# A change to a kernel

A Trainium2 kernel in Tile. Each change is traced through the code before it is run; then its result is given, and at the end why.

## The inputs

From the reference program:

~~~python
D_MODEL = 2048
BATCH = 1
SEQ = 512
DEPTH = 1
N_META = 16
CONV_K = 4
GDN_HEADS = 8
GDN_DK = 128
GDN_DV = 128
GDN_CHUNK = 64
GLA_HEADS = 4
GLA_DK = 128
GLA_DV = 256
GLA_CHUNK = 16
GLA_GATE_RANK = 16
GLA_GATE_NORMALIZER = 16.0
GDN_QK = GDN_HEADS * GDN_DK
GDN_V = GDN_HEADS * GDN_DV
GLA_QK = GLA_HEADS * GLA_DK
GLA_V = GLA_HEADS * GLA_DV
MIX_WIDTH = GDN_V + GLA_V
D_FF = -(-8 * D_MODEL // (3 * 256)) * 256
IN_SPLITS = (2 * GDN_QK + GDN_V, GDN_V, GDN_HEADS, GDN_HEADS, GLA_QK, GLA_QK, GLA_V, GLA_V, GLA_GATE_RANK)
D_IN = sum(IN_SPLITS)
IN_OFFSETS = tuple(int(i) for i in np.cumsum(IN_SPLITS)[:-1])
NORM_EPS = 1e-6
kernel_name = "hybrid_gdn_gla_meta_block"
_first_inputs = setup_inputs
_narrow_inputs = setup_inputs
~~~

The reference program's inputs, by name, type and shape:

~~~text
x: float32 [1, 512, 2048]
meta_tokens: float32 [16, 2048]
attn_norm_w: float32 [1, 2048]
w_in: float32 [1, 2048, 7200]
gdn_conv_w: float32 [1, 4, 3072]
gdn_a_log: float32 [1, 8]
gdn_dt_bias: float32 [1, 8]
gdn_norm_w: float32 [1, 128]
gla_gate_w2: float32 [1, 16, 512]
gla_gate_b: float32 [1, 512]
gla_norm_w: float32 [1, 256]
w_out: float32 [1, 2048, 2048]
ffn_norm_w: float32 [1, 2048]
w_gate: float32 [1, 2048, 5632]
w_up: float32 [1, 2048, 5632]
w_down: float32 [1, 5632, 2048]
final_norm_w: float32 [2048]
~~~

## The kernel

This version passes the check below. Parts that the changes do not touch are left out, as marked.

~~~python
from contextlib import ExitStack
import concourse.bass as bass
import concourse.tile as tile
from concourse import mybir
from concourse.masks import make_identity
from concourse._compat import with_exitstack
F32 = mybir.dt.float32
F32R = mybir.dt.float32r
I32 = mybir.dt.int32
AF = mybir.ActivationFunctionType
ALU = mybir.AluOpType
AX = mybir.AxisListType.X
PSUM = bass.MemoryType.PSUM
DRAM = bass.MemoryType.DRAM
P = 128
D = 2048
KT = D // P
NM = 16
T = 512
NT = T // P
L = NM + T
HL = L // 2
DFF = 5632
EPS = 1e-6
GH, DK = 8, 128
LH = 4
O_Q, O_K, O_V, O_Z, O_A = 0, 1024, 2048, 3072, 4096
O_LQ, O_LK, O_LV, O_LR, O_LO = 4112, 4624, 5136, 6160, 7184
NCH = 5
AR = 18
TB = 18
RAW = 3
WB = 2
HOP = 2
LEV = 4
CS = [NM] + [P] * 4
CO = [0] + [NM + P * i for i in range(4)]
# ... lines 38 to 42 left out
):
    nc = tc.nc
    V, A, G, PE, SP = nc.vector, nc.scalar, nc.gpsimd, nc.tensor, nc.sync
    mm = PE.matmul
    LN_EXP = "natural_log_exp_and_others"
    def pool(stack, name, **kw):
        return stack.enter_context(tc.tile_pool(name=name, bufs=kw.pop("bufs", 1), **kw))
# ... lines 50 to 52 left out
    psM = pool(ctx, "psM", bufs=4, space=PSUM)
# ... lines 54 to 59 left out
    def pd(name):
        return psD.tile([P, 512], F32, name=name, tag="d")
    def pm(name):
        return psM.tile([P, 512], F32, name=name, tag="m")
    def ta(name, w=L):
        return ar.tile([P, 536], F32, name=name, tag="a")[:, 0:w]
    def tb(name, dt=F32):
        return mx.tile([P, 2, P], dt, name=name, tag="b", bufs=TB)
    def two(ap):
        return ap.rearrange("p (h c) -> p h c", h=2)
    def flat(ap):
        return ap.rearrange("p a b -> p (a b)")
    tasks = []
    def tick():
        for t in list(tasks):
            t[1] -= 1
            if t[1] <= 0:
                step(t)
    def step(t):
        try:
            t[1] = next(t[0]) or 1
        except StopIteration:
            tasks.remove(t)
    def spawn(gen):
        tasks.append([gen, 1])
    def drain():
        while tasks:
            tick()
    flags = set()
    def until(f):
        while f not in flags:
            yield 1
    granules = []
    state = {"dma": 0, "split": 0}
    def fetch(i):
        while state["dma"] <= min(i, len(granules) - 1):
            g = granules[state["dma"]]
            g["raw"] = wp.tile([P, g["kk"], g["cols"]], F32, name="raw", tag="raw", bufs=RAW)
            for ap, c in g["loads"]:
                SP.dma_start(out=g["raw"][:, :, c:c + ap.shape[-1]], in_=ap)
            state["dma"] += 1
    def split(i):
        while state["split"] <= min(i, len(granules) - 1):
            fetch(state["split"])
            g = granules[state["split"]]
            raw = g.pop("raw")
            h = wp.tile([P, g["kk"], g["cols"]], F32R, name="wh", tag="wh", bufs=WB)
            l = wp.tile([P, g["kk"], g["cols"]], F32R, name="wl", tag="wl", bufs=WB)
            A.copy(out=h, in_=raw)
            V.tensor_tensor(out=l, in0=raw, in1=h.bitcast(F32), op=ALU.subtract)
            g["w"] = (h, l)
            state["split"] += 1
    def run_granules(a, b):
        for i in range(a, b):
            g = granules[i]
            split(i)
            fetch(i + RAW)
            first = True
            for u in g["units"]:
                u(*g["w"])
                if first:
                    split(i + 1)
                    first = False
                tick()
            g.pop("w")
            if g["after"]:
                g["after"]()
    A.preload_act_table_set(LN_EXP)
    ident = const.tile([P, P], F32, name="ident")
    make_identity(nc, ident)
    ones = const.tile([P, P], F32, name="ones")
    V.memset(ones, 1.0)
    eps_c = const.tile([P, 1], F32, name="eps_c")
    V.memset(eps_c, EPS)
    eps_q = const.tile([P, 1], F32, name="eps_q")
    V.memset(eps_q, EPS * DK)
    one_c = const.tile([P, 1], F32, name="one_c")
    V.memset(one_c, 1.0)
    colA = const.tile([P, P], F32, name="colA")
    colB = const.tile([P, 8], F32, name="colB")
    rowsA, rowsB = mx.tile([P, P], F32, name="rowsA"), tb("rowsB")
# ... lines 141 to 144 left out
    mt = [mx.tile([P, 4, 2, P], F32, name="nt", tag="nt", bufs=2).rearrange("p a b c -> p (a b c)") for _ in range(2)]
# ... lines 146 to 150 left out
    tri = const.tile([P, P], F32, name="tri")
    su = const.tile([P, P], F32, name="su")
    suR = const.tile([P, P], F32R, name="suR")
    onesR = const.tile([P, P], F32R, name="onesR")
    hi64 = const.tile([P, 1], F32, name="hi64")
    rowm = const.tile([P, NCH], F32, name="rowm")
    bd32 = const.tile([P, P], F32, name="bd32")
    lm = {s: const.tile([P, 64], F32, name=f"lm{s}") for s in (1, 2, 4, 8, 16, 32, 64)}
    y0 = const.tile([102, 11, 32], F32, name="y0")
    alog_b = const.tile([P, GH], F32, name="alog_b")
    dtb_b = const.tile([P, GH], F32, name="dtb_b")
    w2_sb = const.tile([NM, LH * DK], F32, name="w2_sb")
    z64s = [mx.tile([P, 2, P], F32, name=f"z64_{i}") for i in range(2)]
    z128s = [mx.tile([P, 2, P], F32, name=f"z128_{i}") for i in range(2)]
    ntms = [mx.tile([32, 2, 32], F32, name=f"ntm{i}") for i in range(2)]
    def t_consts():
        G.affine_select(out=tri, in_=ones, pattern=[[1, P]], compare_op=ALU.is_ge, fill=0.0, base=0,
                        channel_multiplier=-1)
        G.tensor_tensor(out=su, in0=ones, in1=tri, op=ALU.subtract)
        V.memset(hi64, 0.0)
        V.memset(hi64[64:128], 1.0)
        V.memset(rowm, 1.0)
        V.memset(rowm[:, 0:1], 0.0)
        V.memset(rowm[0:NM, 0:1], 1.0)
        G.tensor_copy(out=suR, in_=su)
        G.tensor_copy(out=onesR, in_=ones)
        for t in z64s + z128s + ntms:
            G.memset(t, 0.0)
        yield 2
        def blocks(dst, step, w):
            n, m = dst.shape[1:]
            G.affine_select(out=dst, in_=ones[:, 0:n * m].rearrange("p (n m) -> p n m", m=m),
                            pattern=[[-step, n], [0, m]], compare_op=ALU.is_ge, fill=0.0, base=0, channel_multiplier=1)
            G.affine_select(out=dst, in_=dst, pattern=[[step, n], [0, m]], compare_op=ALU.is_ge, fill=0.0,
                            base=w - 1, channel_multiplier=-1)
        blocks(bd32.rearrange("p (n m) -> p n m", m=32), 32, 32)
        yield 4
        for s in (1, 2, 4, 8, 16, 32, 64):
            blocks(lm[s].rearrange("p (n s) -> p n s", s=s), 2 * s, s)
            yield 4
        V.memset(rowsB, 0.0)
        SP.dma_start(out=rowsB[0:1], in_=gdn_w)
        SP.dma_start(out=rowsB[1:3], in_=gla_w.rearrange("o (r c) -> (o r) c", c=P))
        SP.dma_start(out=rowsB[3:7], in_=gate_b.rearrange("o (r c) -> (o r) c", c=P))
        SP.dma_start(out=alog_b, in_=a_log[0].partition_broadcast(P))
        SP.dma_start(out=dtb_b, in_=dt_bias[0].partition_broadcast(P))
        SP.dma_start(out=w2_sb, in_=w2[0])
        idd = dram.tile([33, 32], F32, name="idd", tag="idd", bufs=1)
        SP.dma_start(out=idd[0:32, :], in_=ident[0:32, 0:32])
        SP.dma_start(out=idd[32:33, :], in_=ident[64:65, 0:32])
        yield 8
        for g in range(3):
            SP.dma_start(out=y0[34 * g:34 * g + 34],
                         in_=idd.rearrange("(i g) c -> g i c", g=3)[g].partition_broadcast(34))
        cps = pm("cps")
        PE.transpose(out=cps[:, 0:P], in_=rowsB, identity=ident)
        V.tensor_copy(out=colB, in_=cps[:, 0:8])
        flags.add("consts")
    def rstd_of(dst, ssq, n):
        A.activation(out=dst, in_=ssq, func=AF.Ln, bias=eps_c[0:ssq.shape[0]], scale=1.0 / n)
        A.activation(out=dst, in_=dst, func=AF.Exp, scale=-0.5)
    def row_bcast(dst, cols, dg):
        n, t = cols.shape
        dg = dg[0:n, 0:t * n].rearrange("p (t n) -> p t n", n=n)
        V.tensor_tensor(out=dg, in0=ident[0:n, None, 0:n].to_broadcast([n, t, n]),
                        in1=cols.unsqueeze(2).to_broadcast([n, t, n]), op=ALU.mult)
        yield 3
        ps = pm("rb")
        mm(out=ps[:, 0:t * n], lhsT=ones[0:n, :], rhs=flat(dg), start=True, stop=True)
        V.tensor_copy(out=dst, in_=ps[:, 0:t * n])
    nA = [npA.tile([P, 8, L], F32R, name=f"nA{i}") for i in range(2)]
    nB = [npB.tile([P, 8, L], F32R, name=f"nB{i}") for i in range(2)]
    def nk(k):
        return [(nA if k < 8 else nB)[i][:, k % 8, :] for i in range(2)]
    R1 = const.tile([P, L], F32, name="R1")
    xv = x.rearrange("b (t p) d -> p (b t) d", p=P)
    ssq = const.tile([P, NT, 4], F32, name="ssq")
    ssm4 = const.tile([NM, 4], F32, name="ssm4")
    ssm = const.tile([NM, 1], F32, name="ssm")
    rs4 = const.tile([P, NT], F32, name="rs4")
    xq = [[ta(f"x{g}_{t}", 512) for t in range(NT)] for g in range(4)]
    def load_x(g):
        for t in range(NT):
            SP.dma_start(out=xq[g][t], in_=xv[:, t, 512 * g:512 * g + 512])
    def n_meta():
        mps = pm("mps")
        for k in range(KT):
            PE.transpose(out=mps[:, NM * k:NM * k + NM], in_=mt[k // 8][0:NM, P * (k % 8):P * (k % 8) + P],
                         identity=ident[0:NM, 0:NM])
        mtmp = flat(tb("mtmp")).rearrange("p (k c) -> p k c", c=NM)
        V.tensor_tensor(out=mtmp, in0=mps[:, 0:256].rearrange("p (k c) -> p k c", c=NM),
                        in1=aw.unsqueeze(2).to_broadcast([P, KT, NM]), op=ALU.mult)
        for i, n in enumerate((nA, nB)):
            A.copy(out=n[0][:, :, 0:NM], in_=mtmp[:, 8 * i:8 * i + 8, :])
            V.tensor_tensor(out=n[1][:, :, 0:NM], in0=mtmp[:, 8 * i:8 * i + 8, :],
                            in1=n[0][:, :, 0:NM].bitcast(F32), op=ALU.subtract)
    def n_tile(k):
        ps = pm("xT")
        for t in range(NT):
            PE.transpose(out=ps[:, P * t:P * t + P], in_=xq[k // 4][t][:, P * (k % 4):P * (k % 4) + P],
                         identity=ident)
        h, l = nk(k)
        A.activation(out=h[:, NM:L], in_=ps, func=AF.Copy, scale=aw[:, k:k + 1])
        V.scalar_tensor_tensor(out=l[:, NM:L], in0=ps, scalar=aw[:, k:k + 1], in1=h[:, NM:L].bitcast(F32),
                               op0=ALU.mult, op1=ALU.subtract)
    def t_norm(k0):
        def sq(g, t):
            A.activation(out=mx.tile([P, L], F32, name="sq", tag="sq")[:, 0:512], in_=xq[g][t], func=AF.Square,
                         accum_out=ssq[:, t, g:g + 1])
# ... lines 260 to 264 left out
        for g in range(4):
            A.activation(out=mx.tile([P, L], F32, name="sq", tag="sq")[0:NM, 0:512],
# ... lines 267 to 277 left out
        yield from row_bcast(R1[:, 0:NM], ssm, mx.tile([P, L], F32, name="dg", tag="sqH"))
        yield from row_bcast(R1[:, NM:L], rs4, mx.tile([P, L], F32, name="dg", tag="sqL"))
        flags.add("R1")
    w_in_v = w_in[0].rearrange("(k p) c -> p k c", p=P)
    def job(loads, evac, full=True, cols=256, mw=P, kk=4, after=None, mid=None, begin=None):
        nct = max(1, cols // P)
        hv = [(0, HL), (HL, L)] if full else [(NM, L)]
        bank = {}
        def unit(ct, k, i):
            def f(wh, wl):
                if k == 0:
                    if ct == 0 and begin:
                        begin()
                    bank[ct] = [pd("dn") for _ in hv]
                w_h, w_l = (w[:, i, mw * ct:mw * ct + mw] for w in (wh, wl))
                n_h, n_l = nk(k)
                for lhs, mov, pi in ((w_h, n_h, 0), (w_h, n_l, 1), (w_l, n_h, 2)):
                    for hi, (a, b) in enumerate(hv):
                        mm(out=bank[ct][hi][0:mw, 0:b - a], lhsT=lhs, rhs=mov[:, a:b],
                           start=(k == 0 and pi == 0), stop=(k == KT - 1 and pi == 2))
                if k == KT - 1:
                    for hi, (a, b) in enumerate(hv):
                        evac(ct, bank[ct][hi][0:mw, 0:b - a], a, b)
            return f
        for g in range(KT // kk):
            granules.append(dict(
                loads=[(w_in_v[:, kk * g:kk * g + kk, c0:c0 + w], c) for c0, w, c in loads], kk=kk, cols=cols,
                units=[unit(ct, kk * g + i, i) for ct in range(nct) for i in range(kk)],
                after=after if g == KT // kk - 1 else mid if g == KT // kk // 2 - 1 else None))
    def r1_evac(dst):
        def ev(ct, ps, a, b):
            V.tensor_tensor(out=dst[ct][:, a:b], in0=ps, in1=R1[0:ps.shape[0], a:b], op=ALU.mult)
        return ev
    tokc = const.tile([P, NCH, 32], F32, name="tokc")
    gT = const.tile([P, NCH, GH], F32, name="gT")
    gTH = const.tile([P, NCH, GH], F32R, name="gTH")
    gTL = const.tile([P, NCH, GH], F32R, name="gTL")
    bT = const.tile([P, NCH, GH], F32, name="bT")
    t1 = const.tile([P, NCH, GH], F32, name="t1")
    t2 = const.tile([P, NCH, GH], F32, name="t2")
    nea = const.tile([P, GH], F32, name="nea")
    exg = const.tile([P, 3, NCH, GH], F32, name="exg")
    neg_egc = const.tile([P, NCH, GH], F32, name="neg_egc")
    abT = const.tile([32, L], F32, name="abT")
    def t_ab():
        yield from until("consts")
        V.memset(tokc, 0.0)
        ps = pm("abt")
# ... lines 326 to 329 left out
        V.tensor_copy(out=tokc[:, 1:NCH, :], in_=ps[:, 32:160].rearrange("p (c x) -> p c x", x=32))
        bc = lambda ap: ap[:, None, :].to_broadcast([P, NCH, GH])
        V.tensor_tensor(out=t1, in0=tokc[:, :, 16:24], in1=bc(dtb_b), op=ALU.add)
        yield 2
        A.activation(out=t2, in_=t1, func=AF.Abs)
# ... lines 335 to 337 left out
        A.activation(out=bT, in_=tokc[:, :, 24:32], func=AF.Exp, scale=-1.0)
        yield 2
        V.scalar_tensor_tensor(out=t1, in0=t1, scalar=0.0, in1=t2, op0=ALU.max, op1=ALU.add)
        V.scalar_tensor_tensor(out=t1, in0=t1, scalar=-1.0, in1=bc(nea), op0=ALU.mult, op1=ALU.mult)
        V.tensor_tensor(out=gT, in0=t1, in1=rowm.unsqueeze(2).to_broadcast([P, NCH, GH]), op=ALU.mult)
        V.tensor_scalar(out=bT, in0=bT, scalar1=1.0, scalar2=None, op0=ALU.add)
        V.reciprocal(out=bT, in_=bT)
        V.tensor_copy(out=gTH, in_=gT)
        V.tensor_tensor(out=gTL, in0=gT, in1=gTH.bitcast(F32), op=ALU.subtract)
        yield 2
        ps = pm("gc")
        for i, m in enumerate((tri, su, ones)):
            mm(out=ps[:, 40 * i:40 * i + 40], lhsT=m, rhs=flat(gT), start=True, stop=True)
        A.activation(out=exg.rearrange("p i c h -> p (i c h)"), in_=ps[:, 0:120], func=AF.Exp)
        V.tensor_scalar(out=neg_egc, in0=exg[:, 0], scalar1=-1.0, scalar2=None, op0=ALU.mult)
        flags.add("ab")
    OM = [None] * 16
    mixd = dram.tile([KT, P, T], F32, name="mixd", tag="mixd", bufs=1)
    def sigmoid(dst, src):
        A.activation(out=dst, in_=src, func=AF.Exp, scale=-1.0)
        A.activation(out=dst, in_=dst, func=AF.Ln, bias=one_c)
        A.activation(out=dst, in_=dst, func=AF.Exp, scale=-1.0)
    def t_silu(t, w):
        sg = mx.tile([P, L], F32, name="sg1", tag="sg1")[:, 0:w]
        sigmoid(sg, t)
        yield 3
        V.tensor_tensor(out=t, in0=t, in1=sg, op=ALU.mult)
    def squares(t, w):
        sq = mx.tile([P, L], F32, name="sq", tag="sq")[:, 0:w]
        sH = mx.tile([P, L], F32R, name="sqH", tag="sqH")[:, 0:w]
        sL = mx.tile([P, L], F32R, name="sqL", tag="sqL")[:, 0:w]
        A.activation(out=sq, in_=t, func=AF.Square)
        A.copy(out=sH, in_=sq)
        V.tensor_tensor(out=sL, in0=sq, in1=sH.bitcast(F32), op=ALU.subtract)
        return sH, sL
    pres = {}
    def gdn_job(j, gi):
        def begin():
            pres[j, gi] = [ta("pre", L + 3) for _ in range(2)]
            for p_ in pres[j, gi]:
                G.memset(p_[:, 0:3], 0.0)
        def ev(ct, ps, a, b):
            V.tensor_tensor(out=pres[j, gi][ct][:, 3 + a:3 + b], in0=ps, in1=R1[:, a:b], op=ALU.mult)
        job([((O_Q, O_K, O_V)[gi] + 256 * j, 256, 0)], ev, begin=begin, after=lambda: flags.add(("pre", j, gi)))
    def t_conv(j, gi):
        res = []
        for h in range(2):
# ... lines 385 to 387 left out
            A.activation(out=acc, in_=pre[:, 0:L], func=AF.Copy, scale=colA[:, t:t + 1])
            yield 1
            for i in range(1, 4):
                V.scalar_tensor_tensor(out=acc, in0=pre[:, i:i + L], scalar=colA[:, 24 * i + t:24 * i + t + 1],
                                       in1=acc, op0=ALU.mult, op1=ALU.add)
                yield 1
            yield from t_silu(acc, L)
            res.append(acc)
            if gi < 2:
                sH, sL = squares(acc, L)
                yield 6
                rs = ta("rs")
                ps = [pm("l2") for _ in range(2)]
                for i, t_ in enumerate((sH, sL)):
                    for p_, (a, b) in zip(ps, ((0, HL), (HL, L))):
                        mm(out=p_[:, 0:HL], lhsT=onesR, rhs=t_[:, a:b], start=(i == 0), stop=(i == 1))
                for p_, (a, b) in zip(ps, ((0, HL), (HL, L))):
                    if gi == 0:
                        A.activation(out=rs[:, a:b], in_=p_[:, 0:HL], func=AF.Ln, bias=eps_q, scale=float(DK))
                    else:
                        A.activation(out=rs[:, a:b], in_=p_[:, 0:HL], func=AF.Ln, bias=eps_c)
                A.activation(out=rs, in_=rs, func=AF.Exp, scale=-0.5)
                yield 3
                V.tensor_tensor(out=acc, in0=acc, in1=rs, op=ALU.mult)
        pres.pop((j, gi))
        return res
    def blk(ap, odd):
        return ap.rearrange("p h (a b c) -> p h a b c", a=2, b=2)[:, :, :, odd, :]
    def t_pair(j):
        hs = 2 * j
        qkv = []
        for gi in range(3):
            yield from until(("pre", j, gi))
            qkv += yield from t_conv(j, gi)
        q, k, v = qkv[0:2], qkv[2:4], qkv[4:6]
        yield from until("ab")
        dn = dram.tile([34, 32, 32], F32, name="dn", tag="dn")
        dy = dram.tile([34, 33, 32], F32, name="dy", tag="dy")
        nt = mx.tile([P, 4, 2, P], F32, name="nt", tag="nt", bufs=2)
        ntm = ntms[j % 2]
        PTs = []
        def decays(c):
            n = CS[c]
            g2 = []
            for gx in (gTH, gTL):
                t = tb("g2", F32R)
                G.tensor_tensor(out=t[0:n, :, 0:n], in0=tri[0:n, None, 0:n].to_broadcast([n, 2, n]),
                                in1=gx[0:n, c, hs:hs + 2].bitcast(F32).unsqueeze(2).to_broadcast([n, 2, n]),
                                op=ALU.mult)
                g2.append(t)
            return g2
        g2 = decays(0)
        yield 3
        for c in range(NCH):
            n, o = CS[c], CO[c]
            pe = pm("pe")
            pev = two(pe[0:n, 0:2 * n])
            for i, t in enumerate(g2):
                mm(out=pev, lhsT=suR[0:n, 0:n], rhs=t[0:n, :, 0:n], start=(i == 0), stop=(i == 1))
            dt = tb("dt")
            A.activation(out=dt[0:n, :, 0:n], in_=pev, func=AF.Exp)
            V.tensor_tensor(out=dt[0:n, :, 0:n], in0=dt[0:n, :, 0:n],
                            in1=tri[0:n, None, 0:n].to_broadcast([n, 2, n]), op=ALU.mult)
            if c > 0:
                pg = pm("pg")
                for i, t in enumerate(g2):
                    mm(out=two(pg[:, 0:256]), lhsT=onesR, rhs=t, start=(i == 0), stop=(i == 1))
                eg = tb("eg")
                A.activation(out=eg, in_=two(pg[:, 0:256]), func=AF.Exp)
# ... lines 457 to 460 left out
            for h in range(2):
                mm(out=pk[0:n, P * h:P * h + n], lhsT=k[h][:, o:o + n], rhs=k[h][:, o:o + n], start=True, stop=True)
            if c > 0:
                for h in range(2):
                    mm(out=pk[:, 256 + P * h:256 + P * h + P], lhsT=k[h][:, o:o + n], rhs=q[h][:, o:o + n],
                       start=True, stop=True)
            for h in range(2):
                V.scalar_tensor_tensor(out=ntm[0:n, h, 0:n] if c == 0 else nt[:, c - 1, h, :],
                                       in0=pk[0:n, P * h:P * h + n],
                                       scalar=bT[0:n, c, hs + h:hs + h + 1], in1=dt[0:n, h, 0:n],
# ... lines 471 to 475 left out
                    G.tensor_tensor(out=q[h][:, o:o + n], in0=q[h][:, o:o + n], in1=eg[:, h, :], op=ALU.mult)
            else:
                pt = None
                SP.dma_start(out=dn[32:34].rearrange("x s c -> s x c"), in_=ntm)
            PTs.append(pt)
            yield 2
        for b in range(4):
            SP.dma_start(out=dn[8 * b:8 * b + 8].rearrange("x s c -> s x c"),
                         in_=nt[32 * b:32 * b + 32, :, :, 32 * b:32 * b + 32].rearrange("p c h x -> p (c h) x"))
        bl = mx.tile([102, 32, 32], F32, name="bl", tag="bl")
        y = mx.tile([102, 11, 32], F32, name="y", tag="y")
        tmp = mx.tile([102, 128], F32, name="tmp", tag="tmp")
        for g in range(3):
            SP.dma_start(out=bl[34 * g:34 * g + 34], in_=dn)
        G.tensor_copy(out=y, in_=y0)
        yield 9
        for s in range(31):
            r, m = s // 3 + 1, 31 - s
            tm = tmp[:, 0:r * m].rearrange("p (a b) -> p a b", a=r)
            V.tensor_tensor(out=tm, in0=y[:, 0:r, s:s + 1].to_broadcast([102, r, m]),
                            in1=bl[:, s:s + 1, s + 1:32].to_broadcast([102, r, m]), op=ALU.mult)
            V.tensor_tensor(out=y[:, 0:r, s + 1:32], in0=y[:, 0:r, s + 1:32], in1=tm, op=ALU.subtract)
            yield 1
        if j > 0:
            yield from until(("scan", j - 1))
        for g in range(3):
            SP.dma_start(out=dy.rearrange("x (i g) c -> g x i c", g=3)[g], in_=y[34 * g:34 * g + 34])
        yc = mx.tile([P, 8, 32], F32, name="yc", tag="yc")
        xc = mx.tile([P, 8, 32], F32, name="xc", tag="xc")
        ym = mx.tile([32, 2, 32], F32, name="ym", tag="ym")
        for b in range(4):
            SP.dma_start(out=yc[32 * b:32 * b + 32], in_=dy[8 * b:8 * b + 8, 0:32].rearrange("x s c -> s x c"))
        SP.dma_start(out=ym, in_=dy[32:34, 0:32].rearrange("x s c -> s x c"))
        yield 12
        V.transpose(out=flat(xc), in_=flat(yc))
        bdv = bd32.rearrange("p (a b) -> p a b", b=32)
        S = mx.tile([P, 2, P], F32, name="S", tag="S", bufs=2)
        ready = {}
        def prepare(c):
            n, o = CS[c], CO[c]
            if c > 0:
                i = c - 1
                yx = mx.tile([P, 2, 320], F32, name="yx", tag="yx", bufs=2)
                yd, xd = yx[:, :, 0:P], yx[:, :, 160:160 + P]
                for dst, s_ in ((yd, yc), (xd, xc)):
                    G.tensor_tensor(out=dst.rearrange("p h (a b) -> p h a b", b=32),
                                    in0=bdv[:, None, :, :].to_broadcast([P, 2, 4, 32]),
                                    in1=s_[:, 2 * i:2 * i + 2, None, :].to_broadcast([P, 2, 4, 32]), op=ALU.mult)
            pt_ = pm("kvT")
            for i_, t in enumerate(k + v):
                PE.transpose(out=pt_[0:n, P * i_:P * i_ + P], in_=t[:, o:o + n], identity=ident)
            kt, vt = tb("kt"), tb("vt")
# ... lines 528 to 536 left out
            for h in range(2):
                mm(out=pz[:, 64 * h:64 * h + 64], lhsT=nt[:, i, h, :], rhs=blk(xd, 0)[:, h], start=True, stop=True)
            V.tensor_tensor(out=blk(z64, 0), in0=pz[:, 0:P].rearrange("p (h a c) -> p h a c", h=2, a=2),
                            in1=bd32.rearrange("p (a b c) -> p a b c", a=2, b=2)[:, None, :, 1, :]
                            .to_broadcast([P, 2, 2, 32]), op=ALU.mult)
            yield
            py = pm("py")
            for h in range(2):
                mm(out=py[:, P * h:P * h + 64], lhsT=z64[:, h, :], rhs=blk(yd, 1)[:, h], start=True, stop=True)
                mm(out=py[:, P * h + 64:P * h + P], lhsT=yd[:, h, :], rhs=blk(z64, 0)[:, h], start=True, stop=True)
            chg = yx[:, :, 32:288].rearrange("p h (a c) -> p h a c", c=64)[:, :, :, 0:32]
            V.tensor_tensor(out=chg, in0=chg, in1=py[:, 0:256].rearrange("p (h a c) -> p h a c", h=2, a=4),
# ... lines 549 to 560 left out
        def scan(c):
# ... lines 562 to 575 left out
            for h in range(2):
                mm(out=pv[0:n, P * h:P * h + P], lhsT=ys[h], rhs=r[0:n, h, :], start=True, stop=True)
            vn = tb("vn")
            V.tensor_tensor(out=vn[0:n], in0=two(pv[0:n, 0:256]),
                            in1=bT[0:n, c, hs:hs + 2].unsqueeze(2).to_broadcast([n, 2, P]), op=ALU.mult)
            yield
            if c > 0:
                po = pm("po")
                for h in range(2):
                    mm(out=po[:, P * h:P * h + P], lhsT=S[:, h, :], rhs=q[h][:, o:o + n], start=True, stop=False)
                    mm(out=po[:, P * h:P * h + P], lhsT=vn[:, h, :], rhs=PTs[c][:, h, :], start=False, stop=True)
            if c < NCH - 1:
                pu = pm("pu")
                for h in range(2):
                    mm(out=pu[:, P * h:P * h + P], lhsT=kt[0:n, h, :], rhs=vn[0:n, h, :], start=True, stop=True)
                if c == 0:
                    V.tensor_copy(out=S, in_=two(pu[:, 0:256]))
                else:
                    for h in range(2):
                        V.scalar_tensor_tensor(out=S[:, h, :], in0=S[:, h, :], scalar=exg[:, 2, c, hs + h:hs + h + 1],
                                               in1=pu[:, P * h:P * h + P], op0=ALU.mult, op1=ALU.add)
            if c > 0:
                for h in range(2):
# ... lines 599 to 604 left out
        for c in range(NCH):
            gens = [scan(c)] + ([prepare(c + 1)] if c < NCH - 1 else [])
            while gens:
                for g in list(gens):
                    try:
                        next(g)
                    except StopIteration:
                        gens.remove(g)
                yield HOP
        flags.add(("scan", j))
        for h in range(2):
            yield from t_norm_o([OM[hs + h]])
        yield from t_gate(0, j)
    def t_norm_o(tiles):
        ps = pm("on")
        for i, t in enumerate(tiles):
            for sq in zip(squares(t, T), (0, 1)):
                if sq[1] == 0:
                    yield 5
                mm(out=ps, lhsT=onesR, rhs=sq[0], start=(i == 0 and sq[1] == 0),
                   stop=(i == len(tiles) - 1 and sq[1] == 1))
        rs = mx.tile([P, L], F32, name="ors", tag="sg1")[:, 0:T]
        rstd_of(rs, ps, P * len(tiles))
        yield 3
        for t in tiles:
            V.tensor_tensor(out=t, in0=t, in1=rs, op=ALU.mult)
        yield 1
    zss = {}
    def gate_job(base, j, **kw):
        def begin():
            zss[base, j] = [ta("zt", T) for _ in range(2)]
        def ev(ct, ps, a, b):
            V.tensor_tensor(out=zss[base, j][ct], in0=ps, in1=R1[:, a:b], op=ALU.mult)
        kw.setdefault("after", lambda: flags.add(("z", base, j)))
        job([((O_Z if base == 0 else O_LR) + 256 * j, 256, 0)], ev, full=False, begin=begin, **kw)
    def t_gate(base, j):
        yield from until(("z", base, j))
        zs = zss.pop((base, j))
        for z in zs:
            yield from t_silu(z, T)
        for i in range(2):
            om = OM[base + 2 * j + i]
            V.scalar_tensor_tensor(out=om, in0=om, scalar=gdnw if base == 0 else colB[:, 1 + i:2 + i], in1=zs[i],
                                   op0=ALU.mult, op1=ALU.mult)
            SP.dma_start(out=mixd[base + 2 * j + i], in_=om)
            yield 1
        flags.add(("mix", base, j))
    lqk, lvs = {}, {}
    def gla_qk_job(j):
        def beginq():
            lqk[j] = [ta("lq", T) for _ in range(2)], [ta("lk") for _ in range(2)]
        def evq(ct, ps, a, b):
            V.scalar_tensor_tensor(out=lqk[j][0][ct], in0=ps, scalar=float(DK) ** -0.5, in1=R1[:, a:b],
                                   op0=ALU.mult, op1=ALU.mult)
        def evk(ct, ps, a, b):
            V.tensor_tensor(out=lqk[j][1][ct][:, a:b], in0=ps, in1=R1[:, a:b], op=ALU.mult)
        job([(O_LQ + 256 * j, 256, 0)], evq, full=False, begin=beginq)
        job([(O_LK + 256 * j, 256, 0)], evk)
    def gla_v_job(h):
        def begin():
            lvs[h] = [ta("lv") for _ in range(2)]
        def ev(ct, ps, a, b):
            V.tensor_tensor(out=lvs[h][ct][:, a:b], in0=ps, in1=R1[:, a:b], op=ALU.mult)
        job([(O_LV + 256 * h, 256, 0)], ev, begin=begin, after=lambda: flags.add(("lv", h)))
    def t_gla(h):
        yield from until(("lv", h))
        q, k = (t[h % 2] for t in lqk[h // 2])
        v = lvs.pop(h)
        gb = colB[:, 3 + h:4 + h]
        F, Gx = ta("F"), ta("Gx")
        e = ta("le")
        G.memset(Gx, 0.0)
        for a, b in ((0, HL), (HL, L)):
            ps = pm("lg")
            mm(out=ps[:, 0:HL], lhsT=w2_sb[:, DK * h:DK * h + DK], rhs=abT[0:NM, a:b], start=True, stop=True)
            A.activation(out=e[:, a:b], in_=ps[:, 0:HL], func=AF.Abs, bias=gb)
            V.tensor_scalar(out=F[:, a:b], in0=ps[:, 0:HL], scalar1=gb, scalar2=0.0, op0=ALU.add, op1=ALU.min)
            yield 1
        A.activation(out=e, in_=e, func=AF.Exp, scale=-1.0)
# ... lines 684 to 686 left out
        sc = ta("sc", T)
        scv = sc.rearrange("p (c x) -> p c x", x=P)
        kx = k[:, NM:L]
        ps = pm("sc")
        for c in range(4):
            mm(out=ps[:, P * c:P * c + P], lhsT=kx[:, P * c:P * c + P], rhs=q[:, P * c:P * c + P],
               start=True, stop=True)
        V.tensor_tensor(out=scv, in0=ps.rearrange("p (c x) -> p c x", x=P),
                        in1=ident[:, None, :].to_broadcast([P, 4, P]), op=ALU.mult)
        kst = mx.tile([P, 4, 2, P], F32, name="nt", tag="nt", bufs=2).rearrange("p a b c -> p (a b c)")
        kss = [kst[:, 0:T], kst[:, T:2 * T]]
        G.memset(kst, 0.0)
        s = 1
        while s <= 64:
            lo = 0 if s <= 8 else NM
            bv = lambda ap, s=s: ap.rearrange("p (n two s) -> p n two s", two=2, s=s)
            cv = lambda ap, s=s: ap.rearrange("p (n s) -> p n s", s=s)
            Fx, Gxx = bv(F[:, NM:L]), bv(Gx[:, NM:L])
            ks = kss[0]
            kss = kss[::-1]
            qe, ke = flat(tb("qe")), flat(tb("ke")) if s > 1 else None
            A.activation(out=cv(qe), in_=Fx[:, :, 1, :], func=AF.Exp, scale=1.0 / 16.0)
            if s > 1:
# ... lines 710 to 715 left out
            G.tensor_tensor(out=Ga[:, :, 0, :], in0=Ga[:, :, 0, :],
                            in1=Fa[:, :, 1, s - 1:s].to_broadcast([P, nb, s]), op=ALU.add)
            G.tensor_tensor(out=Fa[:, :, 1, :], in0=Fa[:, :, 1, :],
                            in1=Fa[:, :, 0, s - 1:s].to_broadcast([P, nb, s]), op=ALU.add)
            yield LEV
            ps = pm("sc")
            for c in range(4):
                mm(out=ps[:, 64 * c:64 * c + 64], lhsT=(kx if s == 1 else ks)[:, P * c:P * c + P],
                   rhs=qe[:, 64 * c:64 * c + 64], start=True, stop=True)
            V.copy_predicated(scv.rearrange("p c (n two s) -> p c n two s", two=2, s=s)[:, :, :, 1, :],
                              cv(lm[s])[:, None, :, :].to_broadcast([P, 4, 64 // s, s]).bitcast(I32),
                              ps[:, 0:256].rearrange("p (c n s) -> p c n s", c=4, s=s))
            s *= 2
        tot = mx.tile([P, 4], F32, name="tot", tag="tot", bufs=2)
        A.activation(out=tot, in_=F[:, NM + P - 1:L:P], func=AF.Exp, scale=1.0 / 16.0)
        A.activation(out=Gx, in_=Gx, func=AF.Exp, scale=1.0 / 16.0)
        A.activation(out=F[:, NM:L], in_=F[:, NM:L], func=AF.Exp, scale=1.0 / 16.0)
        V.tensor_tensor(out=k, in0=k, in1=Gx, op=ALU.mult)
        V.tensor_tensor(out=q, in0=q, in1=F[:, NM:L], op=ALU.mult)
        yield 4
        om = [ta("om", T) for _ in range(2)]
        OM[8 + 2 * h], OM[9 + 2 * h] = om
        tok = {}
        def by_token(c):
            n, o = CS[c], CO[c]
            pt = pm("lT")
            for i, t in enumerate((k, v[0], v[1])):
                PE.transpose(out=pt[0:n, P * i:P * i + P], in_=t[:, o:o + n], identity=ident)
            kt, vf = flat(tb("lkt")), flat(tb("lvt"))
            A.copy(out=kt[0:n, 0:P], in_=pt[0:n, 0:P])
            A.copy(out=vf[0:n], in_=pt[0:n, P:3 * P])
            tok[c] = kt, vf
        S = flat(tb("lS"))
        by_token(0)
        yield 2
        for c in range(NCH):
            n, o = CS[c], CO[c]
            kt, vf = tok.pop(c)
            if c > 0:
                po = pm("lo")
                for i in range(2):
                    mm(out=po[:, P * i:P * i + P], lhsT=S[:, P * i:P * i + P], rhs=q[:, o - NM:o - NM + P],
                       start=True, stop=False)
                    mm(out=po[:, P * i:P * i + P], lhsT=vf[:, P * i:P * i + P], rhs=sc[:, o - NM:o - NM + P],
                       start=False, stop=True)
            if c < NCH - 1:
                pu = pm("lu")
                mm(out=pu[:, 0:256], lhsT=kt[0:n, 0:P], rhs=vf[0:n], start=True, stop=True)
                if c == 0:
                    V.tensor_copy(out=S, in_=pu[:, 0:256])
                else:
                    V.scalar_tensor_tensor(out=S, in0=S, scalar=tot[:, c - 1:c], in1=pu[:, 0:256],
                                           op0=ALU.mult, op1=ALU.add)
                by_token(c + 1)
            if c > 0:
                for i in range(2):
                    A.copy(out=om[i][:, o - NM:o - NM + P], in_=po[:, P * i:P * i + P])
            yield 3
        yield from t_norm_o(om)
        spawn(t_gate(8, h))
    sMA, sH, sMB = ExitStack(), ExitStack(), ExitStack()
    mH, mL = [None] * KT, [None] * KT
    def mix_tile(k, pl, stage):
        mH[k] = pl.tile([P, T], F32R, name=f"mH{k}")
        mL[k] = pl.tile([P, T], F32R, name=f"mL{k}")
        SP.dma_start(out=stage, in_=mixd[k])
        return lambda: (A.copy(out=mH[k], in_=stage),
                        V.tensor_tensor(out=mL[k], in0=stage, in1=mH[k].bitcast(F32), op=ALU.subtract))
# ... lines 784 to 786 left out
        def t_mixA():
            pend = []
            for k in range(8):
                pend.append(mix_tile(k, mixA, ta("mst", T)))
                if len(pend) > 2:
                    pend.pop(0)()
                yield 2
            for f in pend:
                f()
                yield 1
# ... lines 797 to 816 left out
    gate_job(8, 3, mid=low_done)
    n_in = len(granules)
    w_out_v = w_out[0].rearrange("(k p) c -> p k c", p=P)
    hbox = {}
    def tok_major(banks, wv, kbase, ktot, cb, pairs, done, new):
        for g in range(ktot // 2):
            def unit(t, i, g=g):
                def f(wh, wl):
                    k = 2 * g + i
                    if k == 0:
                        banks[t] = new()
                    ts = slice(P * t, P * t + P)
                    hi, lo = pairs(k)
                    for pi, (lhs, mov) in enumerate(((hi, wh), (lo, wh), (hi, wl))):
                        mm(out=banks[t], lhsT=lhs[:, ts], rhs=mov[:, i, :],
                           start=(k == 0 and pi == 0), stop=(k == ktot - 1 and pi == 2))
                    if k == ktot - 1:
                        done(t, cb, banks[t])
                return f
            granules.append(dict(
                loads=[(wv[:, kbase + 2 * g:kbase + 2 * g + 2, 512 * cb:512 * cb + 512], 0)], kk=2, cols=512,
                units=[unit(t, i) for t in range(NT) for i in range(2)], after=None))
    ssh = const.tile([P, NT, 4], F32, name="ssh")
    r2c = const.tile([P, NT], F32, name="r2c")
    R2 = R1[:, 0:T]
    n2 = [None] * KT
    def wo_done(t, cb, ps):
        hv = hbox["h"][:, t, 512 * cb:512 * cb + 512]
        V.tensor_tensor(out=hv, in0=hv, in1=ps, op=ALU.add)
        A.activation(out=hbox["jk"](), in_=hv, func=AF.Square,
                     accum_out=ssh[:, t, cb:cb + 1])
    def n2_tile(k, pl):
        hH = pl.tile([P, T], F32R, name="n2H", tag="n2")
        hL = pl.tile([P, T], F32R, name="n2L", tag="n2")
        n2[k] = (hH, hL)
        ps = pd("hT")
        for t in range(NT):
            PE.transpose(out=ps[:, P * t:P * t + P], in_=hbox["h"][:, t, P * k:P * k + P], identity=ident)
        A.activation(out=hH, in_=ps, func=AF.Copy, scale=fw[:, k:k + 1])
        V.scalar_tensor_tensor(out=hL, in0=ps, scalar=fw[:, k:k + 1], in1=hH.bitcast(F32),
                               op0=ALU.mult, op1=ALU.subtract)
    def t_n2(ks, pl):
        yield 3
        for k in ks:
            n2_tile(k, pl)
            yield 2
    for cb in range(4):
        tok_major({}, w_out_v, 0, KT, cb, lambda k: (mH[k], mL[k]), wo_done, lambda: pm("wo"))
    n_wo = len(granules)
    w_gate_v = w_gate[0].rearrange("(k p) c -> p k c", p=P)
    w_up_v = w_up[0].rearrange("(k p) c -> p k c", p=P)
    w_dn_v = w_down[0].rearrange("(k p) c -> p k c", p=P)
    NB = DFF // 512
    acts = {}
    def up_half(b, c0):
        sgs = {}
        for which, wv in enumerate((w_gate_v, w_up_v)):
            bank = {}
            def done(ct, which, ps, last):
                fp = hbox["fp"]
                if which == 0:
                    sg = sgs[ct] = fp.tile([P, T], F32, name="sg", tag="sg", bufs=3)
# ... lines 879 to 882 left out
                else:
                    u = fp.tile([P, T], F32, name="u", tag="u", bufs=2)
                    V.tensor_tensor(out=u, in0=ps, in1=R2, op=ALU.mult)
                    V.tensor_tensor(out=u, in0=u, in1=sgs[ct], op=ALU.mult)
                    aH = fp.tile([P, T], F32R, name="aH", tag="aH", bufs=8)
                    aL = fp.tile([P, T], F32R, name="aL", tag="aL", bufs=8)
# ... lines 889 to 891 left out
            for g in range(4):
                def unit(ct, k, i, which=which, bank=bank, done=done):
                    def f(wh, wl):
                        if k == 0:
                            bank[ct] = pd("gu")
                        w_h, w_l = (w[:, i, P * ct:P * ct + P] for w in (wh, wl))
                        for pi, (lhs, mov) in enumerate(((w_h, n2[k][0]), (w_h, n2[k][1]), (w_l, n2[k][0]))):
                            mm(out=bank[ct], lhsT=lhs, rhs=mov, start=(k == 0 and pi == 0),
                               stop=(k == KT - 1 and pi == 2))
                        if k == KT - 1:
                            done(ct, which, bank[ct], c0 == DFF - 256 and ct == 1)
                    return f
# ... lines 904 to 906 left out
    ssf = const.tile([P, NT, 4], F32, name="ssf")
    rf = const.tile([P, NT], F32, name="rf")
    ov = out.rearrange("b (t p) d -> p (b t) d", p=P)
    def dn_done(t, cb, ps):
        hv = hbox["h"][:, t, 512 * cb:512 * cb + 512]
        V.tensor_tensor(out=hv, in0=hv, in1=ps, op=ALU.add)
    def dn_last(t, cb, ps):
        h, fwb = hbox["h"], hbox["fwb"]
        dn_done(t, cb, ps)
# ... lines 916 to 930 left out
    def down(b):
        for cb in range(4):
            tok_major({}, w_dn_v, 4 * b, 4, cb, lambda k: acts[b][k], dn_done, lambda: pm("dwn"))
# ... lines 934 to 941 left out
    def last_fetch(i):
        k, cb = last[i]
        lraw[i] = wp.tile([P, 2, 512], F32, name="raw", tag="raw", bufs=RAW)
        SP.dma_start(out=lraw[i], in_=w_dn_v[:, k:k + 2, 512 * cb:512 * cb + 512])
    def last_split(i):
        k, cb = last[i]
        raw = lraw.pop(i)
        for e in range(2):
            h, l = (hbox["n2"][4 * i + 2 * e + q].tile([P, T], F32R, name="wl", tag="n2") for q in range(2))
            A.copy(out=h, in_=raw[:, e, :])
            V.tensor_tensor(out=l, in0=raw[:, e, :], in1=h.bitcast(F32), op=ALU.subtract)
            lw[2 * (i % 2) + e, cb] = h, l
    def t_last():
        for i in range(8):
            last_fetch(i)
            yield 8
            last_split(i)
    def run_last():
        for t in range(NT):
            ts = slice(P * t, P * t + P)
            for cb in range(4):
                ps = pm("dwn")
                for k in range(4):
                    wh, wl = lw[k, cb]
                    hi, lo = acts[NB - 1][k]
                    for pi, (lhs, mov) in enumerate(((hi, wh), (lo, wh), (hi, wl))):
                        mm(out=ps, lhsT=lhs[:, ts], rhs=mov, start=(k == 0 and pi == 0),
                           stop=(k == 3 and pi == 2))
                dn_last(t, cb, ps)
    with tc.manual_schedule():
        load_x(0)
# ... lines 973 to 981 left out
        for k in range(2):
            n_tile(k)
        split(0)
        for k in range(2, 4):
            n_tile(k)
        spawn(t_norm(4))
        spawn(t_consts())
        for j in range(4):
            spawn(t_pair(j))
        def t_glas():
            for h in range(4):
                yield from t_gla(h)
        spawn(t_glas())
        run_granules(0, n_in)
        flags.add(("z", 8, 3))
        run_granules(n_in, n_in + 1)
        drain()
        sNB.close()
        sAr.close()
        sMx.close()
        hp = hbox["hp"] = pool(sH, "hp")
        n2a = pool(sH, "n2a", bufs=24)
        mixB = pool(sMB, "mixB")
        h = hbox["h"] = hp.tile([P, NT, D], F32, name="h")
        def jk():
            return hp.tile([P, 512], F32, name="jk", tag="jk", bufs=3)
        hbox["jk"] = jk
        def t_mixB():
            pend = []
            for k in range(8, KT):
                pend.append(mix_tile(k, mixB, jk()))
                if len(pend) > 2:
                    pend.pop(0)()
                yield 2
            for f in pend:
                f()
                yield 1
            for t in range(NT):
                SP.dma_start(out=h[:, t, :], in_=xv[:, t, :])
                yield 4
        spawn(t_mixB())
        for cb in range(3):
            run_granules(n_in + max(1, 8 * cb), n_in + 8 * cb + 8)
            spawn(t_n2(range(4 * cb, 4 * cb + 4), n2a))
        run_granules(n_in + 24, n_wo)
        drain()
# ... lines 1028 to 1032 left out
        fwb = hbox["fwb"] = fp.tile([P, D], F32, name="fwb")
        hbox["n2"] = [n2a] * 24 + [n2b] * 8
        def t_n2b():
            yield from t_n2(range(12, 16), n2b)
            V.tensor_reduce(out=r2c, in_=ssh, axis=AX, op=ALU.add)
            rstd_of(r2c, r2c, D)
            yield 3
            yield from row_bcast(R2, r2c, jk())
            A.dma_start(out=fwb, in_=final_w.partition_broadcast(P))
# ... lines 1042 to 1050 left out
_INS = ['x', 'meta_tokens', 'attn_norm_w', 'w_in', 'gdn_conv_w', 'gdn_a_log', 'gdn_dt_bias', 'gdn_norm_w',
        'gla_gate_w2', 'gla_gate_b', 'gla_norm_w', 'w_out', 'ffn_norm_w', 'w_gate', 'w_up', 'w_down',
        'final_norm_w']
_OUTS = [((1, T, D), 'float32')]
def kernel(**inputs):
# ... lines 1056 to 1062 left out
    for name in _INS:
        a = _np.ascontiguousarray(inputs[name])
        arrays[f"in_{name}_dram"] = a
        args.append(nc.dram_tensor(f"in_{name}_dram", a.shape, _mybir.dt.from_np(a.dtype), kind="ExternalInput").ap())
    for i, (shape, dtype) in enumerate(_OUTS):
        dt = _mybir.dt.from_np(_np.dtype(dtype))
        args.append(nc.dram_tensor(f"out_{i}_dram", shape, dt, kind="ExternalOutput").ap())
# ... lines 1070 to 1075 left out
~~~

## The check

Each version is built for the chip and then run in the instruction-level simulator with its race detector on. The run must end, and the outputs must be finite and agree with the reference within bounds. A version can fail by a data race, a semaphore race, a deadlock, NaN or inf, wrong values, a read of memory that it has not written, or a refusal by the build. The simulator fills memory that was never written with NaN and refuses most reads of bytes that still belong to an earlier tile. Tile gives a tile its slot at its first write; tiles of one tag take their slots in the order in which the code first writes them, while other ready work may be reordered; a deadlock over slots is found when the kernel is built.

## Change 1, to the kernel above

~~~diff
--- before.py
+++ after.py
@@ -89,6 +89,13 @@
     def until(f):
         while f not in flags:
             yield 1
+    held = {}
+    def acquire(tag, n=1):
+        while held.get(tag, 0) >= n:
+            yield 1
+        held[tag] = held.get(tag, 0) + 1
+    def release(tag):
+        held[tag] -= 1
     granules = []
     state = {"dma": 0, "split": 0}
     def fetch(i):
@@ -344,7 +351,7 @@
         V.reciprocal(out=bT, in_=bT)
         V.tensor_copy(out=gTH, in_=gT)
         V.tensor_tensor(out=gTL, in0=gT, in1=gTH.bitcast(F32), op=ALU.subtract)
-        yield 2
+        yield 6
         ps = pm("gc")
         for i, m in enumerate((tri, su, ones)):
             mm(out=ps[:, 40 * i:40 * i + 40], lhsT=m, rhs=flat(gT), start=True, stop=True)
@@ -358,10 +365,12 @@
         A.activation(out=dst, in_=dst, func=AF.Ln, bias=one_c)
         A.activation(out=dst, in_=dst, func=AF.Exp, scale=-1.0)
     def t_silu(t, w):
+        yield from acquire("sg1")
         sg = mx.tile([P, L], F32, name="sg1", tag="sg1")[:, 0:w]
         sigmoid(sg, t)
         yield 3
         V.tensor_tensor(out=t, in0=t, in1=sg, op=ALU.mult)
+        release("sg1")
     def squares(t, w):
         sq = mx.tile([P, L], F32, name="sq", tag="sq")[:, 0:w]
         sH = mx.tile([P, L], F32R, name="sqH", tag="sqH")[:, 0:w]
@@ -394,13 +403,15 @@
             yield from t_silu(acc, L)
             res.append(acc)
             if gi < 2:
+                yield from acquire("sq")
                 sH, sL = squares(acc, L)
-                yield 6
+                yield 10
                 rs = ta("rs")
                 ps = [pm("l2") for _ in range(2)]
                 for i, t_ in enumerate((sH, sL)):
                     for p_, (a, b) in zip(ps, ((0, HL), (HL, L))):
                         mm(out=p_[:, 0:HL], lhsT=onesR, rhs=t_[:, a:b], start=(i == 0), stop=(i == 1))
+                release("sq")
                 for p_, (a, b) in zip(ps, ((0, HL), (HL, L))):
                     if gi == 0:
                         A.activation(out=rs[:, a:b], in_=p_[:, 0:HL], func=AF.Ln, bias=eps_q, scale=float(DK))
@@ -423,6 +434,7 @@
         yield from until("ab")
         dn = dram.tile([34, 32, 32], F32, name="dn", tag="dn")
         dy = dram.tile([34, 33, 32], F32, name="dy", tag="dy")
+        yield from acquire("nt", 2)
         nt = mx.tile([P, 4, 2, P], F32, name="nt", tag="nt", bufs=2)
         ntm = ntms[j % 2]
         PTs = []
@@ -482,6 +494,7 @@
         for b in range(4):
             SP.dma_start(out=dn[8 * b:8 * b + 8].rearrange("x s c -> s x c"),
                          in_=nt[32 * b:32 * b + 32, :, :, 32 * b:32 * b + 32].rearrange("p c h x -> p (c h) x"))
+        yield from acquire("inv")
         bl = mx.tile([102, 32, 32], F32, name="bl", tag="bl")
         y = mx.tile([102, 11, 32], F32, name="y", tag="y")
         tmp = mx.tile([102, 128], F32, name="tmp", tag="tmp")
@@ -500,13 +513,14 @@
             yield from until(("scan", j - 1))
         for g in range(3):
             SP.dma_start(out=dy.rearrange("x (i g) c -> g x i c", g=3)[g], in_=y[34 * g:34 * g + 34])
+        release("inv")
         yc = mx.tile([P, 8, 32], F32, name="yc", tag="yc")
         xc = mx.tile([P, 8, 32], F32, name="xc", tag="xc")
         ym = mx.tile([32, 2, 32], F32, name="ym", tag="ym")
         for b in range(4):
             SP.dma_start(out=yc[32 * b:32 * b + 32], in_=dy[8 * b:8 * b + 8, 0:32].rearrange("x s c -> s x c"))
         SP.dma_start(out=ym, in_=dy[32:34, 0:32].rearrange("x s c -> s x c"))
-        yield 12
+        yield 18
         V.transpose(out=flat(xc), in_=flat(yc))
         bdv = bd32.rearrange("p (a b) -> p a b", b=32)
         S = mx.tile([P, 2, P], F32, name="S", tag="S", bufs=2)
@@ -612,22 +626,28 @@
                         gens.remove(g)
                 yield HOP
         flags.add(("scan", j))
+        release("nt")
         for h in range(2):
             yield from t_norm_o([OM[hs + h]])
         yield from t_gate(0, j)
     def t_norm_o(tiles):
-        ps = pm("on")
+        ps = None
         for i, t in enumerate(tiles):
-            for sq in zip(squares(t, T), (0, 1)):
-                if sq[1] == 0:
-                    yield 5
-                mm(out=ps, lhsT=onesR, rhs=sq[0], start=(i == 0 and sq[1] == 0),
-                   stop=(i == len(tiles) - 1 and sq[1] == 1))
+            yield from acquire("sq")
+            pair = squares(t, T)
+            yield 9
+            if i == 0:
+                ps = pm("on")
+            for pi, sq in enumerate(pair):
+                mm(out=ps, lhsT=onesR, rhs=sq, start=(i == 0 and pi == 0), stop=(i == len(tiles) - 1 and pi == 1))
+            release("sq")
+        yield from acquire("sg1")
         rs = mx.tile([P, L], F32, name="ors", tag="sg1")[:, 0:T]
         rstd_of(rs, ps, P * len(tiles))
         yield 3
         for t in tiles:
             V.tensor_tensor(out=t, in0=t, in1=rs, op=ALU.mult)
+        release("sg1")
         yield 1
     zss = {}
     def gate_job(base, j, **kw):
@@ -659,7 +679,7 @@
         def evk(ct, ps, a, b):
             V.tensor_tensor(out=lqk[j][1][ct][:, a:b], in0=ps, in1=R1[:, a:b], op=ALU.mult)
         job([(O_LQ + 256 * j, 256, 0)], evq, full=False, begin=beginq)
-        job([(O_LK + 256 * j, 256, 0)], evk)
+        job([(O_LK + 256 * j, 256, 0)], evk, after=lambda: flags.add(("lk", j)))
     def gla_v_job(h):
         def begin():
             lvs[h] = [ta("lv") for _ in range(2)]
@@ -667,9 +687,10 @@
             V.tensor_tensor(out=lvs[h][ct][:, a:b], in0=ps, in1=R1[:, a:b], op=ALU.mult)
         job([(O_LV + 256 * h, 256, 0)], ev, begin=begin, after=lambda: flags.add(("lv", h)))
     def t_gla(h):
-        yield from until(("lv", h))
+        yield from until(("lk", h // 2))
+        if h > 0:
+            yield from until(("levels", h - 1))
         q, k = (t[h % 2] for t in lqk[h // 2])
-        v = lvs.pop(h)
         gb = colB[:, 3 + h:4 + h]
         F, Gx = ta("F"), ta("Gx")
         e = ta("le")
@@ -693,6 +714,7 @@
                start=True, stop=True)
         V.tensor_tensor(out=scv, in0=ps.rearrange("p (c x) -> p c x", x=P),
                         in1=ident[:, None, :].to_broadcast([P, 4, P]), op=ALU.mult)
+        yield from acquire("nt", 2)
         kst = mx.tile([P, 4, 2, P], F32, name="nt", tag="nt", bufs=2).rearrange("p a b c -> p (a b c)")
         kss = [kst[:, 0:T], kst[:, T:2 * T]]
         G.memset(kst, 0.0)
@@ -733,6 +755,10 @@
         V.tensor_tensor(out=k, in0=k, in1=Gx, op=ALU.mult)
         V.tensor_tensor(out=q, in0=q, in1=F[:, NM:L], op=ALU.mult)
         yield 4
+        release("nt")
+        flags.add(("levels", h))
+        yield from until(("lv", h))
+        v = lvs.pop(h)
         om = [ta("om", T) for _ in range(2)]
         OM[8 + 2 * h], OM[9 + 2 * h] = om
         tok = {}
@@ -849,7 +875,7 @@
         hH = pl.tile([P, T], F32R, name="n2H", tag="n2")
         hL = pl.tile([P, T], F32R, name="n2L", tag="n2")
         n2[k] = (hH, hL)
-        ps = pd("hT")
+        ps = pm("hT")
         for t in range(NT):
             PE.transpose(out=ps[:, P * t:P * t + P], in_=hbox["h"][:, t, P * k:P * k + P], identity=ident)
         A.activation(out=hH, in_=ps, func=AF.Copy, scale=fw[:, k:k + 1])
@@ -861,7 +887,7 @@
             n2_tile(k, pl)
             yield 2
     for cb in range(4):
-        tok_major({}, w_out_v, 0, KT, cb, lambda k: (mH[k], mL[k]), wo_done, lambda: pm("wo"))
+        tok_major({}, w_out_v, 0, KT, cb, lambda k: (mH[k], mL[k]), wo_done, lambda: pd("wo"))
     n_wo = len(granules)
     w_gate_v = w_gate[0].rearrange("(k p) c -> p k c", p=P)
     w_up_v = w_up[0].rearrange("(k p) c -> p k c", p=P)
@@ -988,10 +1014,8 @@
         spawn(t_consts())
         for j in range(4):
             spawn(t_pair(j))
-        def t_glas():
-            for h in range(4):
-                yield from t_gla(h)
-        spawn(t_glas())
+        for h in range(LH):
+            spawn(t_gla(h))
         run_granules(0, n_in)
         flags.add(("z", 8, 3))
         run_granules(n_in, n_in + 1)
~~~

### Trace

1. Hunks in order.
- `held`, `acquire`, `release`: Python counters, no chip object.
- `t_ab`: `yield 2` becomes `yield 6` before `gc`.
- `t_silu`: lock "sg1" around tag `sg1`.
- `t_conv`: lock "sq" from `squares` to the `l2` matmuls; 6 becomes 10.
- `t_pair`: lock "nt" with limit 2 until ("scan", j); lock "inv" around `bl`, `y`, `tmp`; 12 becomes 18.
- `t_norm_o`: bank `on` taken later; locks "sq" and "sg1".
- `gla_qk_job`: new flag ("lk", j). `t_gla` waits on it and on ("levels", h-1), takes "nt", and waits for ("lv", h) only before its scan.
- `n2_tile`: `hT` moves from psD to psM; `wo` moves from psM to psD.
- `t_glas` is replaced by four spawned `t_gla(h)`.

2. The lock itself. `while held.get(tag, 0) >= n: yield 1`, then the increment with no yield in between. Generators switch only at a yield, so test and increment cannot be split. `held[tag] -= 1` always follows an acquire by the same generator. No new instruction or semaphore comes from it.

3. `t_ab` with `yield 6`. `gc` is still traced after `gTH` and `gTL`, and `flags.add("ab")` still follows `exg`. Consumers in `t_pair` wait on `until("ab")`. A delay only; parts of `t_ab` are left out.

4. Lock "sg1". Can a holder wait for a second lock? `t_silu` holds it over `sigmoid`, `yield 3` and one multiply. `t_norm_o` holds it over `rstd_of`, `yield 3` and the multiplies. Neither acquires anything inside, so every holder releases within a few ticks.

5. Lock "sq". In `t_conv` the holder traces `squares`, yields 10, allocates two `l2` banks, issues four matmuls and releases. In `t_norm_o` it yields 9, issues two matmuls and releases. No nested acquire. The other printed user of tags `sqH` and `sqL` is the `dg` scratch of `t_norm`, which ends before flag "R1"; its one matmul per `row_bcast` is traced three ticks after the write. That overlap existed only at the start and no conv can hold a "pre" flag much earlier.

6. `t_norm_o`, first trip: i=0, pair is (sH, sL), start on pi=0, stop only if the list has one tile. GDN passes one tile: start on sH, stop on sL. GLA passes two: start at (0,0), stop at (1,1). The flags agree with the old code. Both operands are F32R with `onesR`. Is `ps` bound before use? `if i == 0: ps = pm("on")` precedes the loop.

7. Bank `on` for GLA stays open between the two tiles, through an `acquire("sq")` and `yield 9`. Can open banks use up psM's four? A deadlock needs all four held by groups whose last access, the reader's included, is traced later than the matmul asking for a bank. Another GLA could be in the same place, since tasks are now concurrent. Each enters its scan only after its own ("lv", h), and a V job of 256 columns with kk=4 is 4 granules of 8 units, 32 ticks. The open interval is two contended locks plus 9 ticks, so two at once is plausible and four is not. `l2` takes two banks and closes both in one step. The old version opened the bank across two yields of 5 in the same fashion. Some psM uses in `scan` and `prepare` are left out.

8. Lock "nt", limit 2, against `bufs=2`. Holders are pairs until ("scan", j) and GLA levels. A GLA holder needs only tags `a`, `b`, psM and its own yields, then `release("nt")` before waiting on ("lv", h). So it never sits on the lock while waiting for a job. A pair holder then takes "inv" and `until(("scan", j - 1))`. Can pair 1 hold "inv" while pair 0 lacks "inv" or "nt"? Pair 0's `pre` flags come first, it stands earlier in `tasks`, and its path has the same length; on each tick it polls first. If pair 0 and GLA 0 hold "nt", pair 1 waits and gets it when either finishes. Pair 2 polls after pair 1. No inversion is visible. The setup `mt` tiles on the same tag are read only by early norm work.

9. "inv" release: after the `dy` stores are traced but before they land. The next `bl`, `y`, `tmp` get their slot at first write, after the earlier tile's accessors; tile releases cover that. `yc`, `xc`, `ym` are written after ("scan", j-1), as before.

10. `t_gla` starting at ("lk", h//2): who writes its inputs? `lq` comes from the preceding job, `lk` from the flag's own job. `w2_sb`, `colB` and `lm` come from `t_consts`: yields 2+4+7*4+8 give about 42 ticks. lq and lk alone are 8 granules, 64 ticks, even if they were first. `abT` comes from the ab job, whose place in the order is left out; its consumer `t_ab` only waits on "consts", which suggests it stands early. v is read only in `by_token`, after `v = lvs.pop(h)`, now after the flag. In-place updates of k and q by head h touch index h%2 only.

11. Tag `a`, AR=18. Levels of h now overlap the scan of h-1. GLA may hold lq 2, lk 2, sc for one or two heads, F, Gx, le, and later lv 2 and om 2, beside GDN's six q/k/v, pre, rs, two OM and z tiles. Against that, lv tiles no longer wait idle while levels run, and sc is the only extra that waits for ("lv", h); at `acquire("nt", 2)` F and Gx wait with it. The total cannot be formed, as the job order is left out. This is a real exposure to a slot deadlock.

12. Tag `b`, TB=18. GLA scan: lS plus two kt/vf pairs, 5; levels of the next head: qe, ke, 2. The levels need an "nt" unit, so then at most one pair holds PTs (4). With two pairs, 8 PTs, no levels run. The lock bounds this better than before.

13. `hT` and `wo`. `tok_major` opens `banks[t] = new()` at k=0 for t=0..3: four banks open through eight granules. A full 256-column job opens 2 ct x 2 halves, also four psD banks, so psD holds four. With psM's four that fills the eight banks. `run_granules(n_in, n_in + 1)` now opens four psD banks and then `drain()` runs tasks that use psM. No printed task uses psD there. The next cb's `wo` needs the four to be evacuated by `wo_done`, traced at k=15 before. After wo, `t_n2b` uses psM beside `gu` in psD; `dwn` uses psM only in the down phase, and `hT` opens and closes in one step. The move removes a hazard instead of adding one.

14. `low_done` and the rest of `t_mixA`'s set-up are left out; granule n_in reads mH[0], so GDN's mixd must be written by then. Longer yields add tens of ticks per pair against 32 per job; whether a wait guards it is not printed.

15. Weighing. No certain fault was found: locks have no cycle, flags are set before use, accumulation flags are right, and banks balance. The riskiest new access is the overlap of GLA heads on tag `a`, with no printed line that closes the total; next is the timing of the mixd reads. If it fails, a slot deadlock at build is the most likely form. The forecast is a pass.

Verdict before the run: it passes the check (chance of passing: 66 in 100).

### Result

The version passed the check.

## Why change 1 passed

A near version deadlocked:

~~~text
DeadlockException: Deadlock detected!
Tile wo_9384 (needed by I-9385, InstMatmult from kernel.py::831) is waiting for a slot of tag 'm' of pool 'psM' (bufs=4); all of that tag's slots are held by on_9273, wo_9355, wo_9370, wo_9377.
If the tiles on a line above must be live at the same time, raise bufs= for their tag or give some of them another tag.
  line 1070, in kernel: with _tile.TileContext(nc) as tc:
~~~

From that version to this one (the hunks that bear on the fault; 13 others are left out):

~~~diff
--- before.py
+++ after.py
@@ -613,15 +627,20 @@
                 yield HOP
         flags.add(("scan", j))
+        release("nt")
         for h in range(2):
             yield from t_norm_o([OM[hs + h]])
         yield from t_gate(0, j)
     def t_norm_o(tiles):
-        ps = pm("on")
+        ps = None
         for i, t in enumerate(tiles):
-            for sq in zip(squares(t, T), (0, 1)):
-                if sq[1] == 0:
-                    yield 9
-                mm(out=ps, lhsT=onesR, rhs=sq[0], start=(i == 0 and sq[1] == 0),
-                   stop=(i == len(tiles) - 1 and sq[1] == 1))
+            yield from acquire("sq")
+            pair = squares(t, T)
+            yield 9
+            if i == 0:
+                ps = pm("on")
+            for pi, sq in enumerate(pair):
+                mm(out=ps, lhsT=onesR, rhs=sq, start=(i == 0 and pi == 0), stop=(i == len(tiles) - 1 and pi == 1))
+            release("sq")
+        yield from acquire("sg1")
         rs = mx.tile([P, L], F32, name="ors", tag="sg1")[:, 0:T]
         rstd_of(rs, ps, P * len(tiles))
@@ -850,5 +876,5 @@
         hL = pl.tile([P, T], F32R, name="n2L", tag="n2")
         n2[k] = (hH, hL)
-        ps = pd("hT")
+        ps = pm("hT")
         for t in range(NT):
             PE.transpose(out=ps[:, P * t:P * t + P], in_=hbox["h"][:, t, P * k:P * k + P], identity=ident)
@@ -862,5 +888,5 @@
             yield 2
     for cb in range(4):
-        tok_major({}, w_out_v, 0, KT, cb, lambda k: (mH[k], mL[k]), wo_done, lambda: pm("wo"))
+        tok_major({}, w_out_v, 0, KT, cb, lambda k: (mH[k], mL[k]), wo_done, lambda: pd("wo"))
     n_wo = len(granules)
     w_gate_v = w_gate[0].rearrange("(k p) c -> p k c", p=P)
~~~

The easiest break is granule `n_in`. `tok_major` runs t=0..3 with `banks[t] = new()` at k=0, so four `wo` banks open there and stay open until k=15, in the eighth granule, while tail tasks still trace psM work. `lambda: pd("wo")` now keeps those four out of psM. `n2_tile` runs while later `wo` groups fill psD, so its `hT` goes to `pm("hT")`, opened and read in one step.

The near version had `lambda: pm("wo")`. The message shows the result: the four slots of tag 'm' held by `on_9273`, `wo_9355`, `wo_9370` and `wo_9377`, with `wo_9384` waiting. There, with GLA's two tiles, `t_norm_o` first wrote `on` for one tile and took another `yield 9` before the second tile's matmuls, so the matmuls that finish `on` likely came after the fourth `wo` in the traced order, and the three `wo` banks could not close sooner.

Calling `pm("on")` only after the first yield does not shorten the life of its slot, since a tile takes its slot at its first write, which came after that yield in both versions. For GLA's two tiles `on` still spans two locks and a second `yield 9`; the pool move is what holds.

The rule comes from the message and the code: tiles open together must fit their tag's slots. The kernel before the change also had `pm("wo")`; no printed line guarded it, and its shorter `yield 5` likely closed `on` in time.

On a chip. No chip run of this version is shown, and a pass in the simulator leaves that open.

The trace in hindsight. Step 13 decided it: four `wo` banks open through eight granules, now in psD, while the tasks left for `drain()` use psM. Step 7 had seen the other half, `on` open across yields. One sentence of step 7 is false: the old `on` was first written after the first `yield 5`, so with two tiles its slot spanned one yield of 5, not two. Step 8's list of what a GLA holder needs leaves out tag `tot`, which is also taken before `release("nt")`. The counts hold: 42 ticks of yields in `t_consts`, 64 ticks for lq and lk, 32 for a V job, five tag `b` tiles in the GLA scan.

Step 13's four slots of psD were inferred from `job`, as that pool's line is left out. Step 8 assumed the order of the pairs' flags, and steps 11 and 14 rested on an unprinted job order. The pass settles, for this build, the slot doubt on tag `a` and, in the simulator, the doubt over the `mixd` reads.

To carry over. When a change lets background tasks run later or longer, count the PSUM slots they keep open across a yield together with the groups the main loop opens at once from the same tag, above all at the first granule of the next phase.
